# A change to a kernel

A Trainium2 kernel in raw Bass. Each change is traced through the code before it is run; then its result is given, and at the end why.

## The inputs

From the reference program:

~~~python
D_MODEL = 1024
BATCH = 1
SEQ = 1024
DEPTH = 1
DEC_BATCH = 1
DEC_SEQ = 512
PAST_LEN = 128
MLA_HEADS = 4
MLA_NOPE = 128
MLA_ROPE = 64
MLA_VDIM = 128
MLA_Q_LORA = 256
MLA_KV_LORA = 128
MLA_WIDTH = MLA_HEADS * MLA_VDIM
MLA_SCALE = (MLA_NOPE + MLA_ROPE) ** -0.5
ROPE_BASE = 10000.0
Q_BLOCK = 128
POOL_WINDOWS = (2, 4, 8, 16)
POOL_GROUPS = len(POOL_WINDOWS)
POOL_WIDTH = D_MODEL // 4
POOL_GROUP_DIM = POOL_WIDTH // POOL_GROUPS
GLA_HEADS = 4
GLA_WIDTH = D_MODEL // 4
GLA_KEY = GLA_WIDTH // 2
GLA_DK = GLA_KEY // GLA_HEADS
GLA_DV = GLA_WIDTH // GLA_HEADS
GLA_GATE_RANK = 16
GLA_GATE_NORM = 16.0
GLA_CHUNK = 64
MIX_WIDTH = MLA_WIDTH + POOL_WIDTH + GLA_WIDTH
NORM_EPS = 1e-6
IN_SIZES = (MLA_Q_LORA, MLA_KV_LORA, MLA_ROPE, MLA_WIDTH,
            POOL_WIDTH, POOL_WIDTH,
            GLA_KEY, GLA_KEY, GLA_WIDTH, GLA_GATE_RANK, GLA_GATE_RANK, GLA_WIDTH)
IN_COLS = sum(IN_SIZES)
IN_SPLITS = tuple(int(v) for v in np.cumsum(IN_SIZES)[:-1])
def setup_inputs(seed: int = 0) -> dict:
    key = jax.random.key(seed)
    ks = jax.random.split(key, 20)
    f32 = jnp.float32
    def nrm(k, shape, fan_in):
        return jax.random.normal(k, shape, f32) * (fan_in ** -0.5)
    def gain(k, shape):
        return 1.0 + 0.02 * jax.random.normal(k, shape, f32)
    return {
        "x_prompt": jax.random.normal(ks[0], (BATCH, SEQ, D_MODEL), f32),
        "x_sample": jax.random.normal(ks[1], (DEC_BATCH, DEC_SEQ, D_MODEL), f32),
        "norm_g": gain(ks[2], (DEPTH, D_MODEL)),
        "w_in": nrm(ks[3], (DEPTH, D_MODEL, IN_COLS), D_MODEL),
        "q_norm_g": gain(ks[4], (DEPTH, MLA_Q_LORA)),
        "w_uq": nrm(ks[5], (DEPTH, MLA_Q_LORA, MLA_HEADS * (MLA_NOPE + MLA_ROPE)), MLA_Q_LORA),
        "kv_norm_g": gain(ks[6], (DEPTH, MLA_KV_LORA)),
        "w_ukv": nrm(ks[7], (DEPTH, MLA_KV_LORA, MLA_HEADS * (MLA_NOPE + MLA_VDIM)), MLA_KV_LORA),
        "w_pool": nrm(ks[8], (DEPTH, POOL_GROUPS, POOL_GROUP_DIM, POOL_GROUP_DIM), POOL_GROUP_DIM),
        "pool_scale": gain(ks[9], (DEPTH, POOL_WIDTH)),
        "gk_up_fwd": nrm(ks[10], (DEPTH, GLA_GATE_RANK, GLA_KEY), GLA_GATE_RANK),
        "gk_bias_fwd": 0.1 * jax.random.normal(ks[11], (DEPTH, GLA_KEY), f32),
        "gk_up_bwd": nrm(ks[12], (DEPTH, GLA_GATE_RANK, GLA_KEY), GLA_GATE_RANK),
        "gk_bias_bwd": 0.1 * jax.random.normal(ks[13], (DEPTH, GLA_KEY), f32),
        "gla_norm_g": gain(ks[14], (DEPTH, GLA_DV)),
        "w_out": nrm(ks[15], (DEPTH, MIX_WIDTH, D_MODEL), MIX_WIDTH),
        "final_norm_g": gain(ks[16], (D_MODEL,)),
    }
def setup_inputs(seed=0):
    import zlib
    import numpy as np
    out = dict(_drawn_inputs(seed))
    spreads = {}
    factors = {'norm_g': 4.099,
     'q_norm_g': 34.569,
     'kv_norm_g': 31.957,
     'pool_scale': 85.51,
     'gk_up_fwd': 2.953,
     'gk_bias_fwd': 34.724,
     'gk_up_bwd': 2.968,
     'gk_bias_bwd': 35.704,
     'gla_norm_g': 200.0,
     'final_norm_g': 23.486}
    for name, (base, spread) in spreads.items():
        noise = np.random.default_rng([zlib.crc32(name.encode()), seed]).standard_normal(out[name].shape)
        drawn = base * np.exp(spread * noise) if base else spread * noise
        out[name] = __import__('jax').numpy.asarray(drawn.astype(out[name].dtype))
    for name, factor in factors.items():
        out[name] = (out[name] * factor).astype(out[name].dtype)
    return out
~~~

## The kernel

This version passes the check below. Parts that the changes do not touch are left out, as marked.

~~~python
from contextlib import ExitStack
import concourse.bass as bass
from concourse import mybir
F32 = mybir.dt.float32
F32R = mybir.dt.float32r
ALU = mybir.AluOpType
ACT = mybir.ActivationFunctionType
AX_X = mybir.AxisListType.X
P = 128
D_MODEL = 1024
SEQS = ((0, 1024), (1024, 512))
NT = 1536
TILES = NT // P
KT = D_MODEL // P
# ... lines 15 to 21 stand in the diff
Z_TILES = Z_PLAIN + Z_GATES
CHUNK = 64
CHUNKS = NT // CHUNK
FWD, BWD = 0, 1
HEADS = 4
GATE_RANK = 16
def rows_of(t):
    return bass.ds(t * P, P)
Z_AT = 0
AFTER_Z = Z_PLAIN * NT * 4
# ... lines 32 to 36 left out
class Region:
    def __init__(self, nc, at, end=SBUF_BYTES):
        self.nc, self.at, self.end = nc, at, end
        self.base = -(-nc.sbuf_base // 64) * 64
    def __call__(self, name, shape, dtype=F32):
        size = 4
        for n in shape[1:]:
            size *= n
        at, self.at = self.at, self.at + -(-size // 32) * 32
        assert self.at <= self.end, (name, self.at, self.end)
        return self.nc.alloc_sbuf_tensor_at(name, shape, dtype, offset=self.base + at)
def product(nc, out, a_hi, a_lo, b_hi, b_lo, first=True, last=True):
    nc.tensor.matmul(out, a_hi, b_hi, start=first, stop=False)
    nc.tensor.matmul(out, a_hi, b_lo, start=False, stop=False)
    return nc.tensor.matmul(out, a_lo, b_hi, start=False, stop=last)
X_SLOTS = 4
# ... lines 53 to 61 stand in the diff
BLOCKS = Z_TILES * TB
# ... lines 63 to 68 left out
DK, DV = 32, 64
ENDS = tuple(t0 // CHUNK for t0, _ in SEQS), tuple((t0 + n) // CHUNK - 1 for t0, n in SEQS)
# ... lines 71 to 74 left out
UNIT_CHUNKS = UNIT // CHUNK
# ... lines 76 to 82 stand in the diff
    with ExitStack() as mem:
        sem = cx.semaphore
        sb = Region(nc, AFTER_Z + 2 * H_BYTES, SUMS_AT)
        w_first = sb("z_w_raw", [P, D_MODEL])
        w_hi = sb("z_w_hi", [P, 2, D_MODEL], F32R)
# ... lines 88 to 94 stand in the diff
        pool_edge = sb("z_pool_edge", [P, 2, 2, POOL_PAD])
        pool_mean = sb("z_pool_mean", [P, 2])
# ... lines 97 to 99 left out
        decay = sb("g_decay", [P, 2, CHUNKS])
# ... lines 101 to 109 left out
        q_states = over_lr("g_q_states", [P, 2, HEADS, P])
# ... lines 111 to 116 left out
        g_row = norm("n_g_row", [P, D_MODEL])
# ... lines 118 to 138 stand in the diff
        half_set = sem("n_half_set")
# ... lines 140 to 147 left out
        gate_stored = [sem(f"z_gate_stored{s}") for s in range(2)]
# ... lines 149 to 151 left out
        z_emptied = sem("z_emptied")
        k_rope_stored = sem("z_k_rope_stored")
        early_loaded = sem("z_early_loaded")
        masks_loaded = sem("g_masks_loaded")
        keep_set = sem("z_keep_set")
# ... lines 157 to 162 stand in the diff
        pool_out = sem("g_pool_out")
# ... lines 164 to 166 left out
        v_taken = sem("g_v_taken")
        decay_ready = sem("g_decay_ready")
        k_expo = sem("g_k_expo")
        k_exp_done = sem("g_k_exp_done")
        k_scaled = sem("g_k_scaled")
# ... lines 172 to 179 stand in the diff
        ends_expo = sem("g_ends_expo")
# ... lines 181 to 200 left out
        EARLY_CONSTS, MASKS = 8, 1
# ... lines 202 to 223 left out
        def _(sp):
# ... lines 225 to 228 left out
            def load_w(o):
# ... lines 230 to 240 stand in the diff
            sp.dma_start(ident[:, :], dram["ident"]).then_inc(ident_loaded, 16)
# ... lines 242 to 250 left out
            sp.dma_start(pool_mean[:, :], dram["pool_mean"]).then_inc(early_loaded, 16)
            sp.dma_start(head_ones[:, :], dram["head_ones"]).then_inc(early_loaded, 16)
            sp.dma_start(gla_gain[:, :], dram["gla_gain"]).then_inc(early_loaded, 16)
            sp.dma_start(w_pool[:, :, :], dram["w_pool"]).then_inc(early_loaded, 16)
            sp.dma_start(pool_scale[:, :], dram["pool_scale"]).then_inc(early_loaded, 16)
            load_w(2)
            sp.wait_ge(z_emptied, 5)
# ... lines 258 to 271 stand in the diff
            for s in range(2):
                sp.wait_ge(gate_stored[s], 16 * Z_GATES * TB // 2)
        @block.scalar
        def _(act):
# ... lines 276 to 287 left out
            def split_hi(o):
# ... lines 289 to 291 left out
                nc.scalar.activation(w_hi[:, o % 2, :], raw_of(o)[:, :], ACT.Copy).then_inc(w_hi_ready, 1)
            def empty(i):
# ... lines 294 to 297 left out
                if FIRST_GATE_AT <= o < FIRST_GATE_AT + Z_GATES:
# ... lines 299 to 318 stand in the diff
                act.wait_ge(log_step, 6)
                nc.scalar.activation(decay[:, FWD, :], sums[FWD][:, :, CHUNK], ACT.Exp, scale=GATE_SCALE)\
                  .then_inc(decay_ready, 1)
                nc.scalar.activation(decay[:, BWD, :], sums[BWD][:, ::-1, CHUNK], ACT.Exp, scale=GATE_SCALE)\
                  .then_inc(decay_ready, 1)
            def decay_keys(n):
# ... lines 325 to 331 left out
                else:
                    source = sums[BWD][:, chunks, :CHUNK]
                nc.scalar.activation(k_decayed[:, n % 2, :].rearrange("p (c t) -> p c t", t=CHUNK), source,
# ... lines 335 to 343 stand in the diff
                nc.scalar.activation(values[:, :, 2 * n * P:2 * (n + 1) * P].rearrange("p a (n e) -> p a n e", n=2),
                                     psum[:, 4 + n % 2, :].rearrange("p (n a e) -> p a n e", n=2, a=2),
                                     ACT.Copy).then_inc(v_taken, 1)
            def take_pool(b):
                t = slice(b * BLK, (b + 1) * BLK)
                act.wait_ge(pool_mm, b + 1)
                for m in range(2):
                    nc.scalar.activation(z[:, Z_U + m, t], psum[:, 2 + m, :], ACT.Copy, scale=pool_scale[:, m:m + 1])\
# ... lines 352 to 375 stand in the diff
                    act.wait_ge(q_expo, GROUPS * u + g + 1)
                    nc.scalar.activation(q_level[s][:, group(g), :], q_level[s][:, group(g), :], ACT.Exp, scale=GATE_SCALE)\
                      .then_inc(q_exp_done, 1)
                    act.wait_ge(key_expo, GROUPS * u + g + 1)
                    nc.scalar.activation(k_level[s][:, group(g), :], k_level[s][:, group(g), :], ACT.Exp, scale=GATE_SCALE)\
                      .then_inc(key_exp_done, 1)
            def end_exponentials(u):
                s, chunks = u % 2, slice(u * UNIT_CHUNKS, (u + 1) * UNIT_CHUNKS)
                act.wait_ge(ends_expo, u + 1)
                nc.scalar.activation(q_ends[:, s, 0, :].rearrange("p (c t) -> p c t", t=CHUNK), sums[FWD][:, chunks, 1:],
                                     ACT.Exp, scale=GATE_SCALE).then_inc(ends_exp_done, 1)
                nc.scalar.activation(q_ends[:, s, 1, :], q_ends[:, s, 1, :], ACT.Exp, scale=GATE_SCALE)\
                  .then_inc(ends_exp_done, 1)
            def spread_states(t):
                act.wait_ge(ends_ready, t // 2 + 1)
                if t == 0:
                    act.wait_ge(states_cleared, 1)
                else:
                    act.wait_ge(o_mm, t)
                for head in range(HEADS):
                    rows = slice(DK * head, DK * (head + 1))
                    nc.scalar.activation(q_states[rows, :, head, :], q_ends[rows, (t // 2) % 2, :, (t % 2) * P:(t % 2 + 1) * P],
                                         ACT.Copy).then_inc(q_states_ready, 1)
# ... lines 399 to 436 left out
            def follow(p):
# ... lines 438 to 445 left out
                if at == 2:
# ... lines 447 to 452 left out
                    if t % 2 == 1 and t // 2 + 2 < UNITS:
                        exponentials(t // 2 + 2)
            for i in range(EARLY, BLOCKS):
# ... lines 456 to 506 stand in the diff
            def invert_root(n):
                pool.wait_ge(squares_done, n + 1)
                nc.gpsimd.tensor_tensor(rstd[:, n:n + 1], mean_sq[:, n:n + 1], eps[:, :], ALU.add).then_inc(eps_added, 1)
# ... lines 510 to 512 left out
            def split_lo(o):
                pool.wait_ge(w_hi_ready, o + 1)
                nc.gpsimd.tensor_tensor(w_lo[:, o % 2, :], raw_of(o)[:, :], w_hi[:, o % 2, :].bitcast(F32),
                                        ALU.subtract).then_inc(w_lo_ready, 1)
            def weight_decayed(n):
                pool.wait_ge(k_exp_done, n + 1)
                t = slice((n % TB) * BLK, (n % TB + 1) * BLK)
                nc.gpsimd.tensor_tensor(k_decayed[:, n % 2, :], k_decayed[:, n % 2, :], k[:, t], ALU.mult)\
                  .then_inc(k_scaled, 1)
            def key_exponents(u):
# ... lines 523 to 529 stand in the diff
                    for n in range(IN_GROUP * g, IN_GROUP * (g + 1)):
                        h = SPLITS[n]
                        nc.gpsimd.tensor_tensor(to(k_level[u % 2], n, h, 0), bound(sums[FWD], u, h),
                                                part(sums[FWD], u, h, 0, 1), ALU.subtract)
                        ins = nc.gpsimd.tensor_tensor(to(k_level[u % 2], n, h, 1), part(sums[BWD], u, h, 1, 0),
# ... lines 535 to 542 left out
            def invert_stats(b):
                pool.wait_ge(stats_taken, b + 1)
                nc.gpsimd.tensor_scalar(stats[:, :], stats[:, :], EPS, None, ALU.add).then_inc(stats_eps, 1)
                pool.wait_ge(stats_eps, b + 1)
                nc.gpsimd.tensor_tensor(stats[:, :], stats[:, :], minus_half[:, :].broadcast_to([P, 16]),
                                        ALU.pow).then_inc(stats_ready, 1)
# ... lines 549 to 551 left out
            for n in range(TILES):
                invert_root(n)
                if n in (4, 5):
                    split_lo(n - 4)
# ... lines 556 to 563 stand in the diff
            weight_decayed(2)
            weight_decayed(3)
            split_lo(7)
# ... lines 567 to 569 left out
            pool.wait_ge(k_mm, 2 * TB)
            pool.wait_ge(masks_loaded, 16)
            nc.gpsimd.memset(q_states[:, :, :, :], 0.0).then_inc(states_cleared, 1)
            weight_keys(0)
            split_lo(8)
# ... lines 575 to 588 stand in the diff
            def normalise(n):
                dve.wait_ge(rstd_ready, n + 1)
                nc.vector.scalar_tensor_tensor(out=x_norm[:, n % 2, :], in0=x_in[:, n % X_SLOTS, :],
                                               scalar=rstd[:, n:n + 1], in1=g_row[:, :],
                                               op0=ALU.mult, op1=ALU.mult).then_inc(norm_ready, 1)
            def take_lo(n):
                for half in range(2):
                    dve.wait_ge(hi_ready, 2 * n + half + 1)
                    at = (slice(None), slice(4 * half, 4 * half + 4), slice(n * P, (n + 1) * P))
# ... lines 598 to 604 left out
            def add_up_gates(d):
# ... lines 606 to 614 left out
                nc.vector.tensor_tensor_scan(flat, scan_keep[:, :], flat, 0.0, ALU.mult, ALU.add).then_inc(log_step, 1)
            def key_decays(n):
                chunks = slice(n * BLOCK_CHUNKS, (n + 1) * BLOCK_CHUNKS)
                if n >= 2:
                    dve.wait_ge(k_mm, n - 1)
# ... lines 620 to 661 stand in the diff
                if u >= 2:
                    dve.wait_ge(attn_mm, 2 * u - 2)
                for g in range(GROUPS):
                    for n in range(IN_GROUP * g, IN_GROUP * (g + 1)):
                        h = SPLITS[n]
                        nc.vector.tensor_tensor(to(q_level[u % 2], n, h, 1), part(sums[FWD], u, h, 1, 1),
                                                bound(sums[FWD], u, h), ALU.subtract)
                        ins = nc.vector.tensor_tensor(to(q_level[u % 2], n, h, 0), bound(sums[BWD], u, h),
                                                      part(sums[BWD], u, h, 0, 0), ALU.subtract)
                    ins.then_inc(q_expo, 1)
            def weight_queries(u):
                if u == 0:
                    dve.wait_ge(z_emptied, 7 * TB)
                for g in range(GROUPS):
                    dve.wait_ge(q_exp_done, GROUPS * u + g + 1)
                    nc.vector.scalar_tensor_tensor(
                        out=q_level[u % 2][:, group(g), :], in0=q_level[u % 2][:, group(g), :], scalar=0.5,
                        in1=q[:, unit_tokens(u)].unsqueeze(1).broadcast_to([P, IN_GROUP, UNIT]),
                        op0=ALU.mult, op1=ALU.mult).then_inc(q_ready, 1)
            def end_exponents(u):
# ... lines 682 to 686 left out
                nc.vector.tensor_tensor(q_ends[:, s, 1, :].rearrange("p (c t) -> p c t", t=CHUNK),
                                        sums[BWD][:, chunks, CHUNK:].broadcast_to([P, UNIT_CHUNKS, CHUNK]),
                                        sums[BWD][:, chunks, :CHUNK], ALU.subtract).then_inc(ends_expo, 1)
            def weight_ends(u):
                s = u % 2
                dve.wait_ge(ends_exp_done, 2 * u + 2)
                nc.vector.scalar_tensor_tensor(
                    out=q_ends[:, s, :, :], in0=q_ends[:, s, :, :], scalar=0.5,
# ... lines 695 to 703 stand in the diff
# ... lines 704 to 722 left out
# ... lines 723 to 743 stand in the diff
# ... lines 744 to 754 left out
        def _(pe):
# ... lines 756 to 778 left out
            def make_gates(n):
                d, tb = n // TB, n % TB
                rows = slice(4 * GATE_RANK, 6 * GATE_RANK)
                if n == 0:
                    pe.wait_ge(early_loaded, 16 * EARLY_CONSTS)
                    pe.wait_ge(z_emptied, 5)
# ... lines 785 to 787 left out
# ... lines 788 to 795 stand in the diff
                    t = (2 * n + a // 2) * P
                    mm = nc.tensor.transpose(psum[:, 4 + n % 2, a * P:(a + 1) * P], z[:, Z_V + a % 2, t:t + P], ident[:, :])
                mm.then_inc(v_mm, 1)
            def turn_keys(n):
                pe.wait_ge(k_scaled, n + 1)
                if n < 2:
                    pe.wait_ge(biased, 2 * TB)
                else:
                    pe.wait_ge(k_taken, n - 1)
                for a in range(4):
                    mm = nc.tensor.transpose(psum[:, 6 + n % 2, a * P:(a + 1) * P], k_decayed[:, n % 2, a * P:(a + 1) * P],
                                             ident[:, :])
                mm.then_inc(k_mm, 1)
            def pool_heads(b):
                if b == 0:
                    pe.wait_ge(pool_step, POOL_STEPS)
                    pe.wait_ge(z_emptied, EARLY)
                else:
                    pe.wait_ge(pool_out, 2 * b)
                for m in range(2):
                    mm = nc.tensor.matmul(psum[:, 2 + m, :], w_pool[:, m, :], z[:, Z_U + m, b * BLK:(b + 1) * BLK],
                                          start=True, stop=True)
                mm.then_inc(pool_mm, 1)
# ... lines 819 to 828 stand in the diff
                    for head in range(HEADS):
                        cols = slice(DK * head, DK * (head + 1))
                        for half in range(2):
# ... lines 832 to 845 stand in the diff
# ... lines 846 to 850 left out
                for n in range(LEVELS):
                    for head in range(HEADS):
                        rows = slice(DK * head, DK * (head + 1))
# ... lines 854 to 863 left out
            def output(t):
                b = t // 4
# ... lines 866 to 872 stand in the diff
                for half in range(2):
                    c = 2 * t + half
                    first = True
                    for d in range(2):
                        if c in ENDS[d]:
                            continue
                        at = c - 1 if d == FWD else CHUNKS - 2 - c
# ... lines 880 to 886 stand in the diff
                    cols = slice((head // 2) * 256 + (t % 4) * CHUNK, (head // 2) * 256 + (t % 4 + 1) * CHUNK)
                    for half in range(2):
                        rows = slice(CHUNK * half, CHUNK * (half + 1))
# ... lines 890 to 910 left out
            def mixing(i, half):
                if half == 0:
# ... lines 913 to 915 left out
# ... lines 916 to 964 stand in the diff
# ... lines 965 to 984 left out
HALF_ROPE = ROPE // 2
MLA_SCALE = (NOPE + ROPE) ** -0.5
def phase_mla_prepare(nc, cx, dram, rope_dram, k_rope_dram, z, psum, ident, keep):
    with ExitStack() as mem:
        sem = cx.semaphore
        sb = Region(nc, keep.next_at)
# ... lines 991 to 1003 left out
        squares = [Region(nc, keep.w_q_at)("p_squares0", [P, NT])] + \
# ... lines 1005 to 1020 left out
        pool_step = sem("p_pool_step")
# ... lines 1022 to 1188 left out
        def _(pe):
# ... lines 1190 to 1228 left out
                                         ident[:, :])
# ... lines 1230 to 1236 stand in the diff
        self.cq_lo = high("mla_cq_lo", [P, 2, NT], F32R)
        self.w_q_at = high.at
# ... lines 1239 to 1247 left out
        self.q_scale = high("mla_q_scale", [P, TILES])
# ... lines 1249 to 1255 stand in the diff
        self.share_row = latents("a_share_row", [P, 2, PAIR])
        self.gate_first = latents("o_gate_first", [P, KT, P])
SEQ_TILES = tuple((t0 // P, n // P) for t0, n in SEQS)
QUERY_TILES = [(f + n, f, count) for f, count in SEQ_TILES for n in range(count)]
STEPS = HEADS * TILES
# ... lines 1261 to 1266 left out
    count, tile_end, query_end = 0, {}, {}
# ... lines 1268 to 1279 left out
    count = QUERY_TILES[m % TILES][2] // 4
# ... lines 1281 to 1289 left out
        sem = cx.semaphore
        sb = Region(nc, keep.next_at)
# ... lines 1292 to 1300 left out
        total = sb("a_total", [P, STEPS])
# ... lines 1302 to 1462 left out
            def output(p):
                h = p // (2 * TB)
                pe.wait_ge(share_ready, 2 * p + 2)
                pe.wait_ge(latent_lo_ready, p + 1)
                for n in range(2):
                    nc.tensor.transpose(psum[:, 6 + p % 2, PAIR + n * P:PAIR + (n + 1) * P],
                                        share[:, 2 * p + n:2 * p + n + 1].broadcast_to([P, P]), ident[:, :])
                product(nc, psum[:, 6 + p % 2, :PAIR], keep.w_v_hi[:, h * P:(h + 1) * P], keep.w_v_lo[:, h * P:(h + 1) * P],
                        latent_hi[:, p % 2, :], latent_lo[:, p % 2, :]).then_inc(output_done, 1)
# ... lines 1472 to 1486 left out
        sem = cx.semaphore
        mla_mixed, w_raw = keep.mixed, keep.w_out
        sb = Region(nc, MLA_AT + MLA_BYTES + KT * D_MODEL * 4)
# ... lines 1490 to 1494 left out
        low = Region(nc, Z_AT, Z_V * NT * 4)
# ... lines 1496 to 1498 left out
        squares = low_z("o_squares", [P, 2, D_MODEL])
# ... lines 1500 to 1695 left out
def hymba_encoder_kernel(nc, dram, y_dram):
    with ExitStack() as whole:
        cx = Semaphores(nc, whole)
        scratch = lambda name, shape, dt: nc.dram_tensor(name, shape, dt, kind="Internal").ap()
        psum = whole.enter_context(nc.psum_tensor("psum", [P, 8, BLK], F32))
        ident = Region(nc, SBUF_BYTES, SBUF_BYTES + P * 4)("ident", [P, P])
        gates_dram = scratch("gates_scratch", (Z_GATES, P, NT), F32)
# ... lines 1703 to 1731 left out
        u, rows = g // 2, slice(64 * (g % 2), 64 * (g % 2) + 64)
# ... lines 1733 to 1757 left out
    for tile, start, end, at in IN_COLUMNS:
# ... lines 1759 to 1763 left out
        at = 64 * (g % 2)
# ... lines 1765 to 1802 left out
~~~

## The check

Each version is built for the chip and then run in the instruction-level simulator with its race detector on. The run must end, and the outputs must be finite and agree with the reference within bounds. A version can fail by a data race, a semaphore race, a deadlock, NaN or inf, wrong values, a read of memory that it has not written, or a refusal by the build. The simulator fills memory that was never written with NaN and refuses most reads of bytes that still belong to an earlier tile.

## Change 1, to the kernel above

~~~diff
--- before.py
+++ after.py
@@ -15,7 +15,7 @@
 BLK = 512
 TB = NT // BLK
 EPS = 1e-6
-Z_LR, Z_Q, Z_K, Z_V, Z_U, Z_CQ, Z_CKV = 0, 1, 2, 3, 5, 7, 9
+Z_LR, Z_K, Z_Q, Z_V, Z_U, Z_CQ, Z_CKV = 0, 1, 2, 3, 5, 7, 9
 Z_PLAIN = 10
 Z_GATES = 8
 Z_FIRST_GATE = Z_CQ
@@ -53,9 +53,9 @@
 EARLY_BLOCKS = ((0, 0), (1, 0), (0, 1), (1, 1), (0, 2), (1, 2))
 POOL_PAD = 8
 PADDED = NT + 2 * len(SEQS) * POOL_PAD
-POOL_STEPS = 30
+POOL_STEPS = 22
 POOL_AT = (POOL_PAD, SEQS[0][1] + 3 * POOL_PAD)
-ORDER = (Z_LR, Z_K, Z_U, Z_U + 1, Z_V, Z_V + 1, Z_Q) + tuple(range(Z_FIRST_GATE, Z_FIRST_GATE + Z_GATES)) + \
+ORDER = (Z_LR, Z_U, Z_U + 1, Z_K, Z_V, Z_V + 1, Z_Q) + tuple(range(Z_FIRST_GATE, Z_FIRST_GATE + Z_GATES)) + \
     (Z_CKV + Z_GATES, Z_CQ + Z_GATES, Z_CQ + Z_GATES + 1)
 FIRST_GATE_AT = 7
 GATE_PLACE = (0, 1, 2, 3, 6, 7, 4, 5)
@@ -76,7 +76,8 @@
 GROUPS = 2
 IN_GROUP = len(SPLITS) // GROUPS
 BLOCK_CHUNKS = BLK // CHUNK
-FIRST_LEVEL_BLOCK = 24
+FIRST_LEVEL_BLOCK = 21
+POOL_STEPS_FIRST = 10
 def gla_point(i, half):
     return 2 * (i - FIRST_LEVEL_BLOCK) + half
 def phase_front(nc, cx, dram, gates_dram, pool_dram, k_rope_dram, h_hi, h_lo, z, psum, ident, sums):
@@ -88,7 +89,7 @@
         w_lo = sb("z_w_lo", [P, 2, D_MODEL], F32R)
         stage = sb("z_gate", [P, 2, BLK])
         state_at = sb.at
-        state = sb("g_state", [P, 2, DV, CHUNKS])
+        state = sb("g_state", [P, 2, CHUNKS, DV])
         gate_up = sb("z_gate_up", [P, 2, P])
         w_pool = sb("g_w_pool", [P, 2, P])
         gate_bias = sb("z_gate_bias", [P, 2])
@@ -118,21 +119,19 @@
         soften_mem = Region(nc, Z_CQ * NT * 4, AFTER_Z)
         log_gate = soften_mem("z_log_gate", [P, 2, NT])
         soft = soften_mem("z_soft", [P, NT])
-        pool_mem = Region(nc, Z_CQ * NT * 4, AFTER_Z)
+        pool_mem = Region(nc, Z_Q * NT * 4, (Z_V + 2) * NT * 4)
         window_sums = [pool_mem(f"z_window_sums{n}", [P, PADDED]) for n in range(2)]
-        k_turned = Region(nc, AFTER_Z - 2 * BLK * 4, AFTER_Z)("g_k_turned", [P, 2, 4, P])
+        k_turned = Region(nc, AFTER_Z - 6 * BLK * 4, AFTER_Z)("g_k_turned", [P, 2 * TB, 4, P])
         main = Region(nc, work_at, AFTER_Z)
         q_level, k_level = [], []
         for slot in range(2):
             q_level.append(main(f"g_q_level{slot}", [P, len(SPLITS), UNIT]))
-            spread_at = main.at
             k_level.append(main(f"g_k_level{slot}", [P, len(SPLITS), UNIT]))
         q_ends = main("g_q_ends", [P, 2, 2, UNIT])
         attn = main("g_attn", [P, 2, HEADS, CHUNK])
-        decay_spread = Region(nc, spread_at, AFTER_Z)("g_decay_spread", [P, DV * CHUNKS])
         q, k = z[:, Z_Q, :], z[:, Z_K, :]
         values = z[:, Z_V:Z_V + 2, :]
-        squares = z[:, Z_Q:Z_Q + 2, :]
+        squares = z[:, Z_K:Z_K + 2, :]
         x_loaded = [sem(f"n_x_loaded{s}") for s in range(X_SLOTS)]
         g_loaded = sem("n_g_loaded")
         ident_loaded = sem("n_ident_loaded")
@@ -157,6 +156,7 @@
         gate_mm = sem("z_gate_mm")
         biased = sem("z_biased")
         soft_step = sem("z_soft_step")
+        pool_padded = sem("z_pool_padded")
         log_step = sem("z_log_step")
         pool_step = sem("z_pool_step")
         pool_mm = sem("g_pool_mm")
@@ -172,8 +172,7 @@
         k_mm = sem("g_k_mm")
         k_taken = sem("g_k_taken")
         kv_mm = sem("g_kv_mm")
-        kv_taken = sem("g_kv_taken")
-        state_ready = sem("g_state_ready")
+        state_step = sem("g_state_step")
         q_expo = sem("g_q_expo")
         q_exp_done = sem("g_q_exp_done")
         q_ready = sem("g_q_ready")
@@ -230,11 +229,6 @@
                 if o >= 2:
                     sp.wait_ge(w_lo_ready, 1 if o == 2 else o)
                 sp.dma_start(raw_of(o)[:, :], dram["w_z"][ORDER[o], :, :]).then_inc(w_loaded[int(o == 1)], 16)
-            def store_gate(i):
-                g = i // TB - FIRST_GATE_AT
-                t = (i % TB) * BLK
-                sp.wait_ge(z_emptied, i + 1)
-                sp.dma_start(gates_dram[GATE_PLACE[g], :, t:t + BLK], stage[:, i % 2, :]).then_inc(gate_stored[i % 2], 16)
             load_x(0)
             sp.dma_start(g_row[:, :], dram["norm_g"].partition_broadcast(P)).then_inc(g_loaded, 16)
             load_x(1)
@@ -258,14 +252,11 @@
             sp.dma_start(k_rope_dram[:, :], z[0:4 * GATE_RANK, Z_LR, :]).then_inc(k_rope_stored, 16)
             for o in range(3, Z_TILES):
                 load_w(o)
-                if o == 5:
+                if o == 6:
                     sp.wait_ge(biased, 2 * TB)
                     sp.wait_ge(k_rope_stored, 16)
                     sp.dma_start(level_mask[:, :, :], dram["level_mask"].rearrange("p (l i) -> p l i", l=LEVELS))\
                       .then_inc(masks_loaded, 16)
-                if FIRST_GATE_AT <= o - 2 < FIRST_GATE_AT + Z_GATES:
-                    for tb in range(TB):
-                        store_gate(TB * (o - 2) + tb)
             sp.wait_ge(attn_mm, TILES)
             sp.dma_start(z[:, Z_U:Z_U + 2, :], pool_dram.rearrange("a p t -> p a t")).then_inc(pool_back, 16)
             sp.wait_ge(pool_back, 16)
@@ -299,20 +290,31 @@
                     if i >= TB * FIRST_GATE_AT + 2:
                         act.wait_ge(gate_stored[i % 2], 16 * ((i - TB * FIRST_GATE_AT) // 2))
                     nc.scalar.activation(stage[:, i % 2, :], bank, ACT.Copy).then_inc(z_emptied, 1)
+                    if i > TB * FIRST_GATE_AT:
+                        store_gate(i - 1)
                 elif tile == Z_Q:
                     nc.scalar.activation(z[:, Z_Q, t], bank, ACT.Copy, scale=2.0 * GLA_Q_SCALE).then_inc(z_emptied, 1)
                 else:
+                    if tile == Z_V and tb == 0:
+                        act.wait_ge(pool_step, POOL_STEPS)
                     if i == TB * (FIRST_GATE_AT + Z_GATES):
+                        store_gate(i - 1)
                         act.wait_ge(o_mm, TILES)
                     place = tile if tile < Z_FIRST_GATE else tile - Z_GATES
                     nc.scalar.activation(z[:, place, t], bank, ACT.Copy).then_inc(z_emptied, 1)
+            def store_gate(i):
+                t = (i % TB) * BLK
+                act.wait_ge(z_emptied, i + 1)
+                act.dma_start(gates_dram[GATE_PLACE[i // TB - FIRST_GATE_AT], :, t:t + BLK], stage[:, i % 2, :])\
+                  .then_inc(gate_stored[i % 2], 16)
             def soften(d):
                 act.wait_ge(biased, TB * (d + 1))
                 if d:
-                    act.wait_ge(log_step, 3)
+                    act.wait_ge(log_step, 2)
                 nc.scalar.activation(soft[:, :], log_gate[:, d, :], ACT.Abs).then_inc(soft_step, 1)
                 act.wait_ge(soft_step, 3 * d + 1)
                 nc.scalar.activation(soft[:, :], soft[:, :], ACT.Exp, scale=-1.0).then_inc(soft_step, 1)
+            def finish_softening(d):
                 act.wait_ge(soft_step, 3 * d + 2)
                 nc.scalar.activation(soft[:, :], soft[:, :], ACT.Ln, bias=1.0).then_inc(soft_step, 1)
             def decays():
@@ -335,9 +337,7 @@
                                      ACT.Exp, scale=GATE_SCALE).then_inc(k_exp_done, 1)
             def take_keys(n):
                 act.wait_ge(k_mm, n + 1)
-                if n >= 2:
-                    act.wait_ge(kv_mm, n - 1)
-                nc.scalar.activation(k_turned[:, n % 2, :, :], psum[:, 6 + n % 2, :].rearrange("p (a e) -> p a e", a=4),
+                nc.scalar.activation(k_turned[:, n, :, :], psum[:, 6 + n % 2, :].rearrange("p (a e) -> p a e", a=4),
                                      ACT.Copy).then_inc(k_taken, 1)
             def take_values(n):
                 act.wait_ge(v_mm, n + 1)
@@ -352,24 +352,6 @@
                       .then_inc(pool_out, 1)
                 act.wait_ge(pool_out, 2 * b + 2)
                 act.dma_start(pool_dram[:, :, t].rearrange("a p t -> p a t"), z[:, Z_U:Z_U + 2, t]).then_inc(pool_stored, 16)
-            def take_states(d):
-                act.wait_ge(kv_mm, TB * (d + 1))
-                sign = 1 if d == FWD else -1
-                for far in range(2):
-                    tiles = 8 if far == 0 else 4
-                    for half in range(2):
-                        c = 16 * far + half
-                        places = state[:, d, :, :] if d == FWD else state[:, d, :, ::-1]
-                        nc.scalar.activation(places[:, :, c:c + 2 * tiles - 1:2].rearrange("p e c -> p c e"),
-                                             psum[:, 2 + 2 * far + half, 0:tiles * DV].rearrange("p (c e) -> p c e", e=DV),
-                                             ACT.Copy).then_inc(kv_taken, 1)
-                if d:
-                    act.wait_ge(state_ready, 1)
-                else:
-                    act.wait_ge(decay_ready, 6)
-                nc.scalar.activation(decay_spread[:, :].rearrange("p (e c) -> p e c", c=CHUNKS),
-                                     decay[:, d, :].unsqueeze(1).broadcast_to([P, DV, CHUNKS]), ACT.Copy)\
-                  .then_inc(kv_taken, 1)
             def exponentials(u):
                 s = u % 2
                 for g in range(GROUPS):
@@ -456,51 +438,48 @@
                 for half in range(2):
                     if gla_point(i, half) >= 0:
                         follow(gla_point(i, half))
+                if i == 17:
+                    take_values(0)
+                    take_values(1)
+                    take_keys(2)
+                    take_keys(3)
+                    decay_keys(4)
+                    decay_keys(5)
+                if i == 18:
+                    take_values(2)
+                    take_values(3)
+                    take_keys(4)
+                    take_keys(5)
+                if i == 19:
+                    take_values(4)
+                    take_values(5)
+                    exponentials(0)
+                if i == 20:
+                    end_exponentials(0)
+                    spread_states(0)
+                    exponentials(1)
                 empty(i)
                 if i % TB == TB - 1 and i // TB + 2 < Z_TILES:
                     split_hi(i // TB + 2)
                 if i == 7:
                     soften(FWD)
                 if i == 8:
+                    finish_softening(FWD)
+                if i == 9:
                     soften(BWD)
                 if i == 10:
+                    finish_softening(BWD)
+                if i in (13, 14, 15):
+                    take_pool(i - 13)
+                if i == 13:
                     decays()
-                if i == 11:
                     decay_keys(0)
                     decay_keys(1)
-                if i == 16:
+                if i == 15:
                     take_keys(0)
                     take_keys(1)
                     decay_keys(2)
                     decay_keys(3)
-                if i == 15:
-                    take_pool(0)
-                if i == 16:
-                    take_pool(1)
-                if i == 17:
-                    take_pool(2)
-                    take_values(0)
-                    take_values(1)
-                if i == 18:
-                    for n in range(2, 6):
-                        take_values(n)
-                if i == 19:
-                    take_keys(2)
-                    decay_keys(4)
-                if i == 20:
-                    take_keys(3)
-                    decay_keys(5)
-                    exponentials(0)
-                if i == 21:
-                    take_states(FWD)
-                    take_keys(4)
-                if i == 22:
-                    take_keys(5)
-                if i == 23:
-                    take_states(BWD)
-                    end_exponentials(0)
-                    spread_states(0)
-                    exponentials(1)
             act.wait_ge(pool_stored, 16 * TB)
         @block.gpsimd
         def _(pool):
@@ -523,7 +502,7 @@
                 if u == 0:
                     pool.wait_ge(pool_stored, 16 * TB)
                 if u == 1:
-                    pool.wait_ge(state_ready, 2)
+                    pool.wait_ge(kv_mm, 2 * TB)
                 if u >= 2:
                     pool.wait_ge(attn_mm, 2 * u - 2)
                 for g in range(GROUPS):
@@ -556,8 +535,24 @@
             nc.gpsimd.memset(scan_keep[:, :], 1.0).then_inc(keep_set, 1)
             pool.wait_ge(keep_set, 1)
             nc.gpsimd.memset(scan_keep[:, :].rearrange("p (c t) -> p c t", t=CHUNK + 1)[:, :, 0:1], 0.0).then_inc(keep_set, 1)
-            for o in range(2, 6):
-                split_lo(o)
+            def lay_out_pool(u):
+                even, odd = window_sums
+                if u:
+                    pool.wait_ge(pool_step, POOL_STEPS_FIRST)
+                nc.gpsimd.memset(odd[:, 0:1], 0.0)
+                nc.gpsimd.memset(even[:, 0:POOL_PAD], 0.0)
+                nc.gpsimd.memset(even[:, POOL_AT[1] - 2 * POOL_PAD:POOL_AT[1]], 0.0)
+                nc.gpsimd.memset(even[:, PADDED - POOL_PAD:], 0.0)
+                pool.wait_ge(z_emptied, TB * (u + 2))
+                for (t0, n), at in zip(SEQS, POOL_AT):
+                    ins = nc.gpsimd.tensor_copy(even[:, at:at + n], z[:, Z_U + u, t0:t0 + n])
+                ins.then_inc(pool_padded, 1)
+            split_lo(2)
+            split_lo(3)
+            lay_out_pool(0)
+            split_lo(4)
+            lay_out_pool(1)
+            split_lo(5)
             weight_decayed(0)
             weight_decayed(1)
             split_lo(6)
@@ -575,14 +570,14 @@
             key_exponents(1)
             weight_keys(1)
             for u in range(2, UNITS):
-                split_lo(u + 7)
                 key_exponents(u)
                 if u == 4:
                     invert_stats(0)
                 weight_keys(u)
+                split_lo(u + 7)
             for o in range(UNITS + 7, Z_TILES):
-                if o in (14, 16):
-                    invert_stats(o // 2 - 6)
+                if o in (13, 15):
+                    invert_stats((o - 11) // 2)
                 split_lo(o)
         @block.vector
         def _(dve):
@@ -620,42 +615,30 @@
                 nc.vector.tensor_tensor(k_decayed[:, n % 2, :].rearrange("p (c t) -> p c t", t=CHUNK),
                                         sums[FWD][:, chunks, CHUNK:].broadcast_to([P, BLOCK_CHUNKS, CHUNK]),
                                         sums[FWD][:, chunks, 1:], ALU.subtract).then_inc(k_expo, 1)
-            def end_decays():
-                dve.wait_ge(decay_ready, 2)
-                firsts = ENDS[FWD], tuple(CHUNKS - 1 - c for c in ENDS[BWD])
-                for d in range(2):
-                    for c in firsts[d]:
-                        nc.vector.memset(decay[:, d, c:c + 1], 0.0).then_inc(decay_ready, 1)
             steps = [0]
             def step(instruction):
                 steps[0] += 1
                 instruction.then_inc(pool_step, 1)
                 dve.wait_ge(pool_step, steps[0])
-            def pool_windows():
+            def pool_windows(u):
                 even, odd = window_sums
-                dve.wait_ge(early_loaded, 16 * EARLY_CONSTS)
-                dve.wait_ge(z_emptied, 4 * TB)
-                for u in range(2):
-                    step(nc.vector.memset(even[:, :], 0.0))
-                    step(nc.vector.memset(odd[:, :], 0.0))
+                upper = slice(64, P)
+                dve.wait_ge(pool_padded, u + 1)
+                step(nc.vector.tensor_tensor(odd[:, 1:], even[:, :-1], even[:, 1:], ALU.add))
+                rows = upper if u == 0 else slice(0, P)
+                step(nc.vector.tensor_tensor(even[rows, 1:-1], odd[rows, :-2], odd[rows, 2:], ALU.add))
+                if u == 1:
+                    step(nc.vector.tensor_tensor(odd[:, 2:-2], even[:, :-4], even[:, 4:], ALU.add))
+                    step(nc.vector.tensor_tensor(even[upper, 4:-4], odd[upper, :-8], odd[upper, 8:], ALU.add))
+                for rows, total in ((slice(0, 64), odd), (upper, even)):
                     for (t0, n), at in zip(SEQS, POOL_AT):
-                        step(nc.vector.tensor_copy(even[:, at:at + n], z[:, Z_U + u, t0:t0 + n]))
-                    upper = slice(64, P)
-                    step(nc.vector.tensor_tensor(odd[:, 1:], even[:, :-1], even[:, 1:], ALU.add))
-                    rows = upper if u == 0 else slice(0, P)
-                    step(nc.vector.tensor_tensor(even[rows, 1:-1], odd[rows, :-2], odd[rows, 2:], ALU.add))
-                    if u == 1:
-                        step(nc.vector.tensor_tensor(odd[:, 2:-2], even[:, :-4], even[:, 4:], ALU.add))
-                        step(nc.vector.tensor_tensor(even[upper, 4:-4], odd[upper, :-8], odd[upper, 8:], ALU.add))
-                    for rows, total in ((slice(0, 64), odd), (upper, even)):
-                        for (t0, n), at in zip(SEQS, POOL_AT):
-                            ends = total[rows, at:at + n].rearrange("p (a b) -> p a b", b=POOL_PAD)[:, ::n // POOL_PAD - 1, :]
-                            step(nc.vector.tensor_tensor(ends, ends, pool_edge[rows, u, :, :], ALU.mult))
-                            out = z[rows, Z_U + u, t0:t0 + n]
-                            step(nc.vector.scalar_tensor_tensor(out=out, in0=total[rows, at:at + n],
-                                                                scalar=pool_mean[rows, u:u + 1], in1=out,
-                                                                op0=ALU.mult, op1=ALU.subtract))
-                assert steps[0] == POOL_STEPS
+                        ends = total[rows, at:at + n].rearrange("p (a b) -> p a b", b=POOL_PAD)[:, ::n // POOL_PAD - 1, :]
+                        step(nc.vector.tensor_tensor(ends, ends, pool_edge[rows, u, :, :], ALU.mult))
+                        out = z[rows, Z_U + u, t0:t0 + n]
+                        step(nc.vector.scalar_tensor_tensor(out=out, in0=total[rows, at:at + n],
+                                                            scalar=pool_mean[rows, u:u + 1], in1=out,
+                                                            op0=ALU.mult, op1=ALU.subtract))
+                assert steps[0] == (POOL_STEPS if u else POOL_STEPS_FIRST)
             def query_exponents(u):
                 if u == 0:
                     dve.wait_ge(pool_stored, 16 * TB)
@@ -695,9 +678,30 @@
                     in1=q[:, unit_tokens(u)].unsqueeze(1).broadcast_to([P, 2, UNIT]),
                     op0=ALU.mult, op1=ALU.mult).then_inc(ends_ready, 1)
             def scan_states(d):
-                dve.wait_ge(kv_taken, 5 * d + 5)
-                flat = state[:, d, :, :].rearrange("p e c -> p (e c)")
-                nc.vector.tensor_tensor_scan(flat, decay_spread[:, :], flat, 0.0, ALU.mult, ALU.add).then_inc(state_ready, 1)
+                dve.wait_ge(kv_mm, TB * (d + 1))
+                if d == FWD:
+                    dve.wait_ge(decay_ready, 2)
+                counts = [n // CHUNK for _, n in (SEQS if d == FWD else SEQS[::-1])]
+                done = CHUNKS * d
+                last = [0, 0]
+                for n in range(max(counts)):
+                    for run, count in enumerate(counts):
+                        if n >= count:
+                            continue
+                        at = counts[0] * run + n
+                        c = at if d == FWD else CHUNKS - 1 - at
+                        col = (c // 2 % 8) * DV
+                        added = psum[:, 2 + 2 * (c // 16) + c % 2, col:col + DV]
+                        if n == 0:
+                            ins = nc.vector.tensor_copy(state[:, d, at, :], added)
+                        else:
+                            dve.wait_ge(state_step, last[run])
+                            ins = nc.vector.scalar_tensor_tensor(out=state[:, d, at, :], in0=state[:, d, at - 1, :],
+                                                                 scalar=decay[:, d, at:at + 1], in1=added,
+                                                                 op0=ALU.mult, op1=ALU.add)
+                        ins.then_inc(state_step, 1)
+                        done += 1
+                        last[run] = done
             def choose(t):
                 if t == 0:
                     dve.wait_ge(masks_loaded, 16 * MASKS)
@@ -723,21 +727,21 @@
             dve.wait_ge(early_loaded, 16 * EARLY_CONSTS)
             for n in range(2 * TB):
                 add_bias(n)
-            for d in range(2):
-                add_up_gates(d)
+            pool_windows(0)
+            add_up_gates(FWD)
+            pool_windows(1)
+            add_up_gates(BWD)
             dve.wait_ge(k_rope_stored, 16)
             key_decays(0)
             key_decays(1)
-            pool_windows()
             key_decays(2)
-            end_decays()
             query_exponents(0)
             query_exponents(1)
             weight_queries(0)
             scan_states(FWD)
             end_exponents(0)
+            weight_ends(0)
             scan_states(BWD)
-            weight_ends(0)
             for t in range(TILES):
                 u = t // 2
                 choose(t)
@@ -788,8 +792,8 @@
                 nc.tensor.matmul(psum[:, 6 + n % 2, :], gate_up[rows, d, :], z[rows, Z_LR, tb * BLK:(tb + 1) * BLK],
                                  start=True, stop=True).then_inc(gate_mm, 1)
             def turn_values(n):
-                if n == 0:
-                    pe.wait_ge(z_emptied, 6 * TB)
+                if n % 2 == 0:
+                    pe.wait_ge(z_emptied, 5 * TB + n // 2 + 1)
                 if n >= 2:
                     pe.wait_ge(v_taken, n - 1)
                 for a in range(4):
@@ -819,10 +823,11 @@
             def add_up(n):
                 d, tb = n // TB, n % TB
                 if n == 0:
-                    pe.wait_ge(v_taken, TILES // 2)
                     pe.wait_ge(pool_out, 2 * TB)
+                if n < TB:
+                    pe.wait_ge(v_taken, 2 * n + 2 if n < TB - 1 else TILES // 2)
                 if n == TB:
-                    pe.wait_ge(kv_taken, 4)
+                    pe.wait_ge(state_step, CHUNKS)
                 pe.wait_ge(k_taken, n + 1)
                 for a in range(4):
                     t = 4 * tb + a
@@ -832,14 +837,14 @@
                             rows = slice(CHUNK * half, CHUNK * (half + 1))
                             at = (t % 8) * DV
                             mm = nc.tensor.matmul(psum[cols, 2 + 2 * (t // 8) + half, at:at + DV],
-                                                  k_turned[rows, n % 2, a, cols],
+                                                  k_turned[rows, n, a, cols],
                                                   values[rows, head // 2, t * P + (head % 2) * DV:t * P + (head % 2 + 1) * DV],
                                                   start=True, stop=True, skip_group_check=True)
                 mm.then_inc(kv_mm, 1)
             def compare(t):
                 u, s = t // 2, (t // 2) % 2
                 if t == 0:
-                    pe.wait_ge(kv_taken, 9)
+                    pe.wait_ge(state_step, 2 * CHUNKS)
                 else:
                     pe.wait_ge(attn_step, STEPS_IN_MASK * t)
                 if t % 4 == 2 and t > 4:
@@ -866,7 +871,7 @@
                 pe.wait_ge(attn_step, STEPS_IN_MASK * (t + 1))
                 pe.wait_ge(q_states_ready, HEADS * (t + 1))
                 if t == 0:
-                    pe.wait_ge(state_ready, 2)
+                    pe.wait_ge(state_step, 2 * CHUNKS)
                     pe.wait_ge(k_taken, 2 * TB)
                 elif t % 4 == 0:
                     pe.wait_ge(o_taken, 2 * b)
@@ -880,7 +885,7 @@
                         for head in range(HEADS):
                             cols = slice((head // 2) * 256 + (t % 4) * CHUNK, (head // 2) * 256 + (t % 4 + 1) * CHUNK)
                             nc.tensor.matmul(psum[64 * (head % 2):64 * (head % 2) + 64, 6 + half, cols],
-                                             state[:, d, :, at], q_states[:, d, head, half * CHUNK:(half + 1) * CHUNK],
+                                             state[:, d, at, :], q_states[:, d, head, half * CHUNK:(half + 1) * CHUNK],
                                              start=first and head < 2, stop=False, skip_group_check=True)
                         first = False
                 for head in range(HEADS):
@@ -916,49 +921,37 @@
                     if i == 7:
                         make_gates(4)
                         make_gates(5)
-                    if i == 16:
+                    if i in (13, 14, 15):
+                        pool_heads(i - 13)
+                    if i == 15:
                         turn_keys(0)
                         turn_keys(1)
-                        pool_heads(0)
                     if i == 17:
-                        pool_heads(1)
+                        turn_keys(2)
+                        turn_keys(3)
                     if i == 18:
-                        pool_heads(2)
+                        turn_keys(4)
+                        turn_keys(5)
                     if i == 19:
-                        turn_values(2)
-                        turn_values(3)
+                        add_up(2)
                     if i == 20:
-                        add_up(0)
-                        turn_keys(2)
-                    if i == 21:
-                        add_up(1)
-                        turn_keys(3)
-                    if i == 22:
-                        turn_keys(4)
-                    if i == 23:
-                        add_up(4)
+                        for n in range(TB, 2 * TB):
+                            add_up(n)
                 else:
                     if i == 6:
                         make_gates(2)
                         make_gates(3)
+                    if 16 <= i < 19:
+                        turn_values(2 * (i - 16))
+                        turn_values(2 * (i - 16) + 1)
                     if i == 18:
-                        turn_values(0)
-                        turn_values(1)
-                    if i == 19:
-                        turn_values(4)
-                        turn_values(5)
-                    if i == 21:
-                        add_up(2)
-                    if i == 22:
-                        add_up(3)
-                        turn_keys(5)
-                    if i == 23:
-                        add_up(5)
+                        add_up(0)
+                        add_up(1)
                 p = gla_point(i, half)
                 if p >= 0 and p % 3 == 0 and p // 3 < TILES:
                     compare(p // 3)
-                if p >= 4 and (p - 4) % 3 == 0 and (p - 4) // 3 < TILES:
-                    output((p - 4) // 3)
+                if p >= 3 and p % 3 == 0 and p // 3 <= TILES:
+                    output(p // 3 - 1)
                 if p >= 17 and (p - 17) % 12 == 0 and (p - 17) // 12 < TB:
                     sum_squares((p - 17) // 12)
                 if p >= 20 and (p - 20) % 12 == 0 and (p - 20) // 12 < TB:
@@ -1230,7 +1223,7 @@
             mm.then_inc(tokens_mm, 1)
 class MlaKeep:
     def __init__(self, nc):
-        low = Region(nc, Z_Q * NT * 4, Z_Q * NT * 4 + 2 * NT * 4)
+        low = Region(nc, Z_K * NT * 4, Z_K * NT * 4 + 2 * NT * 4)
         high = Region(nc, MLA_AT)
         self.mixed = high("mla_mixed", [P, HEADS, NT])
         self.cq_hi = high("mla_cq_hi", [P, 2, NT], F32R)
@@ -1249,7 +1242,7 @@
         self.next_at = high.at
         self.k_rope = low("mla_k_rope", [P, NT], F32R)
         self.k_rope_lo = low("mla_k_rope_lo", [P, NT], F32R)
-        self.low_free = Region(nc, Z_AT, Z_Q * NT * 4)
+        self.low_free = Region(nc, Z_AT, Z_K * NT * 4)
         self.w_out = Region(nc, MLA_AT + MLA_BYTES)("o_w_raw", [P, KT, D_MODEL])
         latents = Region(nc, Z_CQ * NT * 4, AFTER_Z)
         self.weights = latents("a_weights", [P, SLOTS, 1024])
~~~

### Trace

1. Hunks in order.
- `Z_K`/`Z_Q` swap planes 1 and 2. `ORDER` becomes LR, U, U+1, K, V, V+1, Q. `POOL_STEPS` 30 to 22, `FIRST_LEVEL_BLOCK` 24 to 21.
- `state` becomes `[P, 2, CHUNKS, DV]`. `window_sums` move to planes from Z_Q. `k_turned` grows to six slots. `decay_spread` goes.
- `pool_padded` and `state_step` are added; `kv_taken` and `state_ready` go.
- Gate stores move from SP to ACT.
- `soften` is split, its wait 3 becoming 2. `take_keys` loses its `kv_mm` wait. `take_states` is removed.
- ACT's schedule is rewritten, with blocks for i = 17 to 20 placed before `empty(i)`.
- Pool gains `lay_out_pool`, and `split_lo(u + 7)` moves.
- DVE: `pool_windows(u)`, `scan_states` straight from PSUM, and a new order.
- PE: new waits and placements; `output` at p = 3(t+1). `MlaKeep` follows the plane swap.

2. Space for the pool windows. `PADDED` = 1536 + 32 = 1568, so two buffers take 2·1568·4 = 12544 bytes, against three planes of 6144 = 18432. They cover planes 2, 3 and 256 bytes of plane 4. Do Z_V or Z_Q land there too early? V's first block is i = 12, and `if tile == Z_V and tb == 0: act.wait_ge(pool_step, POOL_STEPS)` holds it; Q comes later on the same engine. Closed.

3. Padding values. `POOL_AT` = (8, 1048). Data columns are 8..1031 and 1048..1559; memsets cover 0..7, 1032..1047 and 1560..1567, and odd's column 0. Every column of `even` is therefore written before the first DVE read. The count is 1+1+8 = 10 for u = 0 and 4+8 = 12 for u = 1, total 22, which matches both constants. `lay_out_pool(1)` waits `pool_step` 10 before overwriting. No fault in the values.

4. Progress up to block 16. `lay_out_pool(0)` waits `z_emptied` 6, the early blocks. `lay_out_pool(1)` waits 9, that is `empty(8)`. ACT finishes FWD softening at i = 8, so DVE can pass `add_up_gates(FWD)` to `pool_windows(1)`. PE's `pool_heads(0)` at i = 13 and ACT's `empty(12)` both wait for step 22, and nothing in that chain needs block 12. `split_lo(4)` needs `w_hi_ready` 5, set by `split_hi(4)` after `empty(8)`. No cycle here. The wait `log_step` 2 depends on left-out lines of `add_up_gates`.

5. Values and keys. V+1 holds blocks 15 to 17; `turn_values(2·tb)` waits `5 * TB + n // 2 + 1` = 16, 17, 18, each exactly the V+1 block needed. `add_up(0)` reads tiles 0..3, and `v_taken` 2 covers them. `add_up(2)` writes banks 4 and 5 after `v_taken` 6. `turn_keys(2)` at i = 17 needs `k_taken` 1 from ACT's i = 15. These agree.

6. `scan_states` operands: for n > 0, in0 is SBUF state and in1 is PSUM, so only one tensor input is in PSUM, as the Trainium skill's PSUM page requires. Each run waits for its own previous step through `last[run]`. Both runs' starts are copies, replacing the zeroed decays. Count: 16 + 8 = 24 per direction = `CHUNKS`, so `state_step` 24 and 48 are correct.

7. ACT at i = 20. The loop body reads:
`if i == 20: end_exponentials(0); spread_states(0); exponentials(1)`, then `empty(i)`, then `split_hi(i // TB + 2)`.
All three calls stand in front of `empty(20)` and `split_hi(8)`. Does any of them need something that these two produce?

8. First call. `end_exponentials(0)` starts with `act.wait_ge(ends_expo, u + 1)`, value 1. The only increment is in DVE's `end_exponents(0)`. DVE's order is `query_exponents(0)`, `query_exponents(1)`, `weight_queries(0)`, `scan_states(FWD)`, `end_exponents(0)`. `weight_queries(0)` begins `if u == 0: dve.wait_ge(z_emptied, 7 * TB)`, which is 21.
Each `empty` adds one, as `store_gate`'s wait `z_emptied, i + 1` for block i assumes. Blocks 0..19 give 20. Block 20 is Q's third block (Q is index 6 in `ORDER`, blocks 18, 19, 20), and its increment is `empty(20)` itself, queued on ACT behind `end_exponentials(0)`.
Thus ACT waits for `ends_expo` 1, DVE waits for `z_emptied` 21 ahead of producing it, and the 21st increment is behind ACT's wait. The Trainium skill's overview gives each engine its own instruction stream, and a wait on that stream is not skipped; ScalarE's queue is strict FIFO by the PSUM page. The cycle is closed on every schedule.

9. Can another increment supply 21? The printed increments of `z_emptied` are in `empty`'s branches, one per branch. The left-out lines of `empty` cover its start and cannot credit a later block without breaking `turn_values` and `store_gate`, which count one per block. In the version before, these calls were at i = 23 after `empty(23)`, when 24 increments existed, so the wait was met there.

10. Third call, independently. `exponentials(1)` waits `key_expo` 2·1 + 0 + 1 = 3, from Pool's `key_exponents(1)`. Pool reaches that only after `split_lo(8)`, which waits `w_hi_ready` 9. `split_hi(8)` comes when i // 3 + 2 = 8 and i % 3 = 2, so i = 20, after `empty(20)`. Even with the first cycle gone, ACT would wait for Pool and Pool for ACT.

11. Does something fail earlier? `k_turned` covers the last 12288 bytes of z, and `q_ends` and `attn` lie at the end of `main`, whose start `work_at` is left out. The `end_exponents(0)` write could meet `k_turned` slots read by `add_up(3)` and later. Lines 682 to 686, holding its waits, are left out, so that stays open. But DVE never gets past `weight_queries(0)`, so that write is never issued. At i = 19, `exponentials(0)` needs `q_expo` 1 (issued before `weight_queries(0)`) and `key_expo` 1 on `sums` that are ready, so block 19 passes and the stop occurs at i = 20.

12. Remaining places. `store_gate(i)` on ACT waits for `z_emptied` i+1 and stores block i's slot; `gate_stored` protects reuse. `output(t)` follows `compare(t + 1)` at the same point; the ACT partner `follow` is mostly left out. `MlaKeep` still takes planes 1 and 2.

13. Weighing. Data layout, pool windows and the state scan hold. The ordering at i = 20 does not: ACT, DVE and the 21st `z_emptied` form a cycle, with a second one through `split_lo(8)`. The possible overlap at `q_ends` is unproved and lies beyond the stop. The forecast is a deadlock.

Verdict before the run: it deadlocks (chance of passing: 3 in 100).

### Result

The version deadlocked.

~~~text
DeadlockException: Deadlock detected!
simulate(): machine quiescent with 19 timeline(s) still parked — deadlock:
  core 0 I-1167: parked on SemWait { wait: SyncWait { sync_type: semaphore, id: 121, ant_name: Some("z_emptied"), wait_mode: sem_ge_imm, wait_value: Some(21), wait_reg: None }, receive_overhead_ns: 11 }
  core 0 I-148: parked on SemWait { wait: SyncWait { sync_type: semaphore, id: 119, ant_name: Some("z_w_lo_ready"), wait_mode: sem_ge_imm, wait_value: Some(9), wait_reg: None }, receive_overhead_ns: 0 }
  core 0 I-2362: parked on SemWait { wait: SyncWait { sync_type: semaphore, id: 145, ant_name: Some("g_state_step"), wait_mode: sem_ge_imm, wait_value: Some(24), wait_reg: None }, receive_overhead_ns: 12 }
  core 0 I-394: parked on SemWait { wait: SyncWait { sync_type: semaphore, id: 149, ant_name: Some("g_ends_expo"), wait_mode: sem_ge_imm, wait_value: Some(1), wait_reg: None }, receive_overhead_ns: 8 }
  core 0 I-874: parked on SemWait { wait: SyncWait { sync_type: semaphore, id: 118, ant_name: Some("z_w_hi_ready"), wait_mode: sem_ge_imm, wait_value: Some(9), wait_reg: None }, receive_overhead_ns: 35 }
[cut]
~~~

## Trying a fix

Steps 8 and 10 found this: `ends_expo` 1, `z_emptied` 21, `w_hi_ready` 9. The cut message also parks `add_up(3)` on `state_step` 24, behind `weight_queries(0)` and likely ahead of block 20's last matmul. ACT's three calls must follow `empty(20)` and `split_hi(8)`; `scan_states(FWD)` must precede `weight_queries(0)`.

~~~diff
--- before.py
+++ after.py
@@ -455,11 +455,11 @@
                     take_values(5)
                     exponentials(0)
+                empty(i)
+                if i % TB == TB - 1 and i // TB + 2 < Z_TILES:
+                    split_hi(i // TB + 2)
                 if i == 20:
                     end_exponentials(0)
                     spread_states(0)
                     exponentials(1)
-                empty(i)
-                if i % TB == TB - 1 and i // TB + 2 < Z_TILES:
-                    split_hi(i // TB + 2)
                 if i == 7:
                     soften(FWD)
@@ -738,9 +738,9 @@
             query_exponents(0)
             query_exponents(1)
+            scan_states(FWD)
             weight_queries(0)
-            scan_states(FWD)
+            scan_states(BWD)
             end_exponents(0)
             weight_ends(0)
-            scan_states(BWD)
             for t in range(TILES):
                 u = t // 2
~~~

`scan_states(FWD)` needs only `kv_mm` 3 and `decay_ready` 2, so `add_up(3)` to `add_up(5)` can run before block 20 is emptied. ACT then supplies `z_emptied` 21 and `w_hi_ready` 9. With `scan_states(BWD)` ahead of `end_exponents(0)`, `kv_mm` 6 also guards the `k_turned` bytes that `q_ends` likely covers. No count changes. Left-out waits in `follow` and a hidden race remain the risk, but a pass is more likely. Chance of passing: 77 in 100.

The patched version passed the check.

The run confirms the patched version, which was not run on a chip. The fault is cured; the price is that ACT's three calls no longer run ahead of `empty(20)`.

"must follow" and "must precede" are too strong as a whole: `z_emptied` 21 covers all of Q, though unit 0 reads 256 tokens, all in block 18. A wait for 19 there, with waits of their own for the later units, would let `weight_queries(0)` pass without block 20. It would not be enough alone: while `split_lo(8)` stands ahead of `key_exponents(1)` on Pool, `exponentials(1)` must still follow `split_hi(8)`, by step 10. No hunk was tested alone. Block 20's last matmul and the `q_ends` overlap were guesses at left-out lines.

## Why change 1 failed

The deciding rule, from the code and the Trainium skill's overview, is that each engine runs its own stream and meets others only through semaphores. An increment queued behind a wait cannot serve that wait, even through other engines. Before the change these calls came after `empty(23)`, when 24 increments had been issued and `split_hi(8)` stood ahead of them. A chip would hang too.

The trace in hindsight. The forecast was right. Step 8 decided it: the count of 20 against 21 and the order inside ACT's loop body account for the parked waits. Step 10's second cycle is real, though the message does not prove it, since the first cycle alone would also leave `w_hi_ready` parked at 9; the patched version has neither cycle.

Step 6 is right about the counts of `state_step` but, like the rest of the trace, misses an order: `add_up(3)`, placed at `i = 20`, waits for `state_step` 24 from `scan_states(FWD)`, which stands behind DVE's wait for `z_emptied` 21. If block 20's last matmul comes after `add_up(3)` on PE, which rests on left-out lines, that is a further cycle, and moving ACT's calls alone would not have opened it.

Step 11 is incomplete: it names only the first waits of `exponentials(0)`, `q_expo` 1 and `key_expo` 1, and with g = 1 they reach 2 for both. Its conclusion, a stop at `i = 20`, holds.

Steps 4 and 11 rested partly on left-out lines, `add_up_gates` and lines 682 to 686; the first run shows ACT past those `log_step` waits. It does not settle the possible meeting of `q_ends` and `k_turned`, since DVE stopped first. Nor does the second: in the patched version `scan_states(BWD)` waits for `kv_mm` 6 ahead of `end_exponents(0)`, so `add_up(3)` to `add_up(5)` have read their slots by then, whatever lines 682 to 686 hold.

To carry over. When a call is moved ahead of the block work in an engine's loop body, count the semaphore increments issued before it, and follow each wait in the call through the other engines to see whether any needs the increment now queued behind it.
